# A change to a kernel

A Trainium2 kernel in raw Bass. Each change is traced through the code before it is run; then its result is given, and at the end why.

## The inputs

From the reference program:

~~~python
D_MODEL = 1024
BATCH = 1
SEQ = 512
DEPTH = 1
HEAD_DIM = 64
N_HEADS_NSA = 8
N_KV_NSA = 2
GROUP_NSA = N_HEADS_NSA // N_KV_NSA
N_HEADS_DIL = 8
ROPE_THETA = 500000.0
ROPE_DIM = HEAD_DIM // 4
CMP_BLOCK = 32
CMP_STRIDE = 16
CMP_HIDDEN = 256
SLC_BLOCK = 64
SLC_TOPK = 16
WIN_NSA = 512
DIL_CONFIGS = ((128, 1), (512, 4), (2048, 16))
BAND_BLOCK = 128
SLC_CHUNK = 64
N_EXPERTS = 32
TOP_K = 4
D_FF = D_MODEL
SWIGLU_LIMIT = 7.0
SWIGLU_ALPHA = 1.702
RMS_EPS = 1e-6
NEG_INF = -1e30
FORCE_SCORE = 1e9
Q_NSA = N_HEADS_NSA * HEAD_DIM
KV_NSA = N_KV_NSA * HEAD_DIM
Q_DIL = N_HEADS_DIL * HEAD_DIM
MIX_WIDTH = Q_NSA + Q_DIL
IN_WIDTHS = (Q_NSA, KV_NSA, KV_NSA, KV_NSA, KV_NSA, KV_NSA, KV_NSA, 3 * N_HEADS_NSA, Q_DIL, Q_DIL, Q_DIL)
IN_WIDTH = sum(IN_WIDTHS)
IN_SPLITS = tuple(int(s) for s in np.cumsum(IN_WIDTHS)[:-1])
SCALE = HEAD_DIM ** -0.5
kernel_name = "hybrid_nsa_dilated_moe_layer"
_drawn_inputs = setup_inputs
def setup_inputs(seed: int = 0) -> dict:
    key = jax.random.key(seed)
    ks = jax.random.split(key, 26)
    f32 = jnp.float32
    L = DEPTH
    def nrm(k, shape, scale):
        return jax.random.normal(k, shape, f32) * scale
    def gain(k, shape):
        return 1.0 + 0.05 * jax.random.normal(k, shape, f32)
    start = jax.random.randint(ks[2], (BATCH, 1), 0, 2048, jnp.int32)
    return {
        "x": nrm(ks[0], (BATCH, SEQ, D_MODEL), 1.0),
        "c": nrm(ks[1], (BATCH, D_MODEL), 1.0),
        "positions": start + jnp.arange(SEQ, dtype=jnp.int32)[None, :],
        "w_ada": nrm(ks[3], (L, D_MODEL, 6 * D_MODEL), D_MODEL ** -0.5),
        "b_ada": nrm(ks[4], (L, 6 * D_MODEL), 0.02),
        "g_pre_mix": gain(ks[5], (L, D_MODEL)),
        "g_post_mix": gain(ks[6], (L, D_MODEL)),
        "g_pre_ffn": gain(ks[7], (L, D_MODEL)),
        "g_post_ffn": gain(ks[8], (L, D_MODEL)),
        "w_in": nrm(ks[9], (L, D_MODEL, IN_WIDTH), D_MODEL ** -0.5),
        "cmp_pos": nrm(ks[10], (L, CMP_BLOCK, HEAD_DIM), 0.1),
        "w_cmp_k1": nrm(ks[11], (L, CMP_BLOCK * HEAD_DIM, CMP_HIDDEN), (CMP_BLOCK * HEAD_DIM) ** -0.5),
        "w_cmp_k2": nrm(ks[12], (L, CMP_HIDDEN, HEAD_DIM), CMP_HIDDEN ** -0.5),
        "w_cmp_v1": nrm(ks[13], (L, CMP_BLOCK * HEAD_DIM, CMP_HIDDEN), (CMP_BLOCK * HEAD_DIM) ** -0.5),
        "w_cmp_v2": nrm(ks[14], (L, CMP_HIDDEN, HEAD_DIM), CMP_HIDDEN ** -0.5),
        "g_out_nsa": gain(ks[15], (L, Q_NSA)),
        "g_out_dil": gain(ks[16], (L, Q_DIL)),
        "w_o": nrm(ks[17], (L, MIX_WIDTH, D_MODEL), MIX_WIDTH ** -0.5),
        "w_router": nrm(ks[18], (L, D_MODEL, N_EXPERTS), D_MODEL ** -0.5),
        "b_router": nrm(ks[19], (L, N_EXPERTS), 0.01),
        "w_up": nrm(ks[20], (L, N_EXPERTS, D_MODEL, 2 * D_FF), D_MODEL ** -0.5),
        "b_up": nrm(ks[21], (L, N_EXPERTS, 2 * D_FF), 0.02),
        "w_down": nrm(ks[22], (L, N_EXPERTS, D_FF, D_MODEL), D_FF ** -0.5),
        "b_down": nrm(ks[23], (L, N_EXPERTS, D_MODEL), 0.02),
    }
def setup_inputs(seed=0):
    import zlib
    import numpy as np
    out = dict(_drawn_inputs(seed))
    spreads = {}
    factors = {'b_up': 6.024, 'b_down': 8.0}
    for name, (base, spread) in spreads.items():
        noise = np.random.default_rng([zlib.crc32(name.encode()), seed]).standard_normal(out[name].shape)
        drawn = base * np.exp(spread * noise) if base else spread * noise
        out[name] = __import__('jax').numpy.asarray(drawn.astype(out[name].dtype))
    for name, factor in factors.items():
        out[name] = (out[name] * factor).astype(out[name].dtype)
    return out
~~~

## The kernel

This version passes the check below. Parts that the changes do not touch are left out, as marked.

~~~python
from contextlib import ExitStack
import numpy as np
import concourse.bass as bass
from concourse import mybir
ALU = mybir.AluOpType
ACT = mybir.ActivationFunctionType
AX = mybir.AxisListType
F32 = mybir.dt.float32
BF16 = mybir.dt.bfloat16
I32 = mybir.dt.int32
U32 = mybir.dt.uint32
P = 128
SEQ = 512
D = 1024
NT = SEQ // P
KT = D // P
HD = 64
N_EXP = 32
TOP_K = 4
DFF = 1024
EPS = 1e-6
# ... lines 22 to 26 left out
N_SLC, N_WIN, N_DIL = 0, 1, 2
MAGIC = 12582912.0
MAX_CH = 98
C_ID, C_QUART, C_KEEP = 0, 128, 130
C_TRI, C_MB, C_MULT, C_CM, C_CV, C_US, C_INVF, C_SEL4 = 130, 258, 770, 1282, 1410, 1538, 1666, 1674
C_PCOL, C_TOK, C_KEYC, C_THIRD, C_ORD, C_KEYR, C_I96, C_ALL = 1675, 1676, 1677, 1678, 1679, 1680, 1712, 1812
def order_of_ranks():
    turn = [11, 8, 27, 0, 10, 29, 3, 12, 17, 2, 15, 23, 9, 7, 22, 6, 20, 1, 14, 25, 26, 4, 13, 21, 28, 19, 5, 18, 16, 24]
    place = [0, 1] + [0] * (N_EXP - 2)
# ... lines 36 to 46 left out
        mult = (dist >= 0) * ((dist <= 128).astype(int) + (dist % 4 == 0) + (dist % 16 == 0))
# ... lines 48 to 68 left out
def hybrid_layer(nc, a, out):
# ... lines 70 to 82 left out
    with ExitStack() as ctx:
        W_ALL = 53200
        arena = ctx.enter_context(nc.sbuf_tensor("arena", [P, W_ALL], F32))
        ps = ctx.enter_context(nc.psum_tensor("ps", [P, 8, 512], F32))
# ... lines 87 to 98 left out
        def bc(ap, axis, n):
            v = ap.unsqueeze(axis)
            shape = list(v.shape)
            shape[axis] = n
            return v.broadcast_to(shape)
# ... lines 104 to 112 left out
        yrows = take(26624, NT, D)
        kc = take(26624, 4, SEQ)
        blk = take(30720, 16, 4, 32)
        hT = take(32768, KT, SEQ)
        xs = take(36864, NT, D)
# ... lines 118 to 123 left out
        oT = hT
# ... lines 125 to 137 left out
        ident = ck[:, C_ID:C_ID + P]
        bsel = put(3, 4, SLOTS, dt=BF16)
        ab2 = put(16)
# ... lines 141 to 143 left out
        gidx_all, slot_i, gk = put(MAX_CH, dt=I32), put(16, dt=I32), put(NT, TOP_K)
# ... lines 145 to 161 left out
        def const(at, n):
            return cf[:, at - C_KEEP:at - C_KEEP + n]
# ... lines 164 to 168 left out
        R_AT = cur[0]
        pbuf = put(4, 512)
# ... lines 171 to 177 left out
        brow = put(32)
        st, orstd = put(6, 8), put(8)
        wr, ones_f = put(KT, 32), put(P)
# ... lines 181 to 189 left out
        lg = take(R_AT, NT, 32)
        top8, idx8 = take(R_AT + 128, NT, 8), take(R_AT + 160, NT, 8, dt=U32)
        eidx = take(R_AT + 192, NT, TOP_K)
        onehot = take(R_AT + 256, 16, 32)
        maskb = take(R_AT + 768, NT, 32, dt=BF16)
# ... lines 195 to 207 left out
        xn2 = yrows
# ... lines 209 to 211 left out
        RING = [(("ada", n), n % 2) for n in range(4)] + [(("in", 0), 0)] + \
# ... lines 213 to 216 left out
               [(("c1", 0), 0), (("wo", 0), 0), (("wo", 1), 1)]
        at_ring = {item: n for n, (item, slot) in enumerate(RING)}
        IN_COLS = [(0, 512), (512, 1024), (1024, 1304), (1304, 1816), (1816, 2328), (2328, 2840)]
        def ring_view(n):
            (kind, m), slot = RING[n]
            v = ring[slot]
            if kind == "c1":
                return v.rearrange("p (m n) -> p m n", n=256)
            w = IN_COLS[m][1] - IN_COLS[m][0] if kind == "in" else 512
            return v[:, 0:KT * w].rearrange("p (k n) -> p k n", n=w)
# ... lines 227 to 234 left out
        consts_in, x_in, vec_in, c_in, pos_in, w2_in, bias_in, wr_in, wv_in = [
            sem(n) for n in ("consts_in", "x_in", "vec_in", "c_in", "pos_in", "w2_in", "bias_in", "wr_in",
# ... lines 237 to 244 left out
        sumsq, ms_ready, root_ready = [sem(n) for n in ("sumsq", "ms_ready", "root_ready")]
        xn_ready, tile_tr, ev_dve, ev_act = [sem(n) for n in ("xn_ready", "tile_tr", "ev_dve", "ev_act")]
        pj_ps, pj_ev, roped, tg_ps, tg_ev, ab_ready = [
            sem(n) for n in ("pj_ps", "pj_ev", "roped", "tg_ps", "tg_ev", "ab_ready")]
# ... lines 249 to 257 left out
        sq_added, osum_ps, orstd_ready, y_nsa, y_sum, yg_ready = [
            sem(n) for n in ("sq_added", "osum_ps", "orstd_ready", "y_nsa", "y_sum", "yg_ready")]
        diag_ready, diag_ps, wo_ps, x2_ready, x2_out, xn2_out, logit_ps, mask_ready, count_ps, ctab_ready = [
            sem(n) for n in ("diag_ready", "diag_ps", "wo_ps", "x2_ready", "x2_out", "xn2_out", "logit_ps",
                             "mask_ready", "count_ps", "ctab_ready")]
        gx_in, gx_out = sem("gx_in"), sem("gx_out")
        tile_in = [[sem(f"tile_in{par}{n}") for n in range(6)] for par in range(2)]
        tile_used = [sem(f"tile_used{n}") for n in range(6)]
# ... lines 266 to 272 stand in the diff
            sem(n) for n in ("pick_ready", "pick_ps", "idx_ready", "gathered", "xg_turned", "xgT_ready")]
        glu_ready, sig_ready, act_ready, y_ready, turn = [
            sem(n) for n in ("glu_ready", "sig_ready", "act_ready", "y_ready", "pool_turn")]
        actT_ready = [sem("actT_ready0"), sem("actT_ready1")]
# ... lines 277 to 281 left out
        fin_pool, fin_dve = sem("fin_pool"), sem("fin_dve")
        PJ = {n: NT * n for n in range(6)}
        GROUPS = [("qraw", j) for j in range(4)] + [("qrot", j) for j in range(4)] + \
# ... lines 285 to 292 stand in the diff
        block = ctx.enter_context(nc.Block())
        @block.sync
        def _(sp):
            sp.dma_start(ck, consts[:, 0:C_KEEP]).then_inc(consts_in, 16)
            sp.dma_start(cf, consts[:, C_KEEP:C_ALL]).then_inc(consts_in, 16)
            sp.dma_start(cvec[:, :], c_d.rearrange("a (p j) -> (a p) j", j=KT)).then_inc(c_in, 16)
            vecs = [("b_ada", 48), ("g_pre_mix", 8), ("g_post_mix", 8), ("g_pre_ffn", 8), ("g_post_ffn", 8),
                    ("g_out_nsa", 4), ("g_out_dil", 4)]
            row = 0
            for name, n in vecs:
                sp.dma_start(vr[row:row + n, :], a[name].rearrange("l (r q) -> (l r) q", q=P)).then_inc(vec_in, 16)
                row += n
            by_place = a["b_ada"][:, 3 * D:5 * D].rearrange("l (z p j) -> p (l z) j", z=2, p=P)
            sp.dma_start(vp[:, 0:2, :], by_place, allow_slow_non_contiguous=True).then_inc(wr_in, 16)
            sp.dma_start(vp[:, 2, :], a["g_pre_ffn"].rearrange("l (p j) -> p (l j)", p=P),
                         allow_slow_non_contiguous=True).then_inc(wr_in, 16)
            sp.dma_start(cposr, a["cmp_pos"][0].rearrange("(m s) d -> m (s d)", s=2)).then_inc(vec_in, 16)
            for i in range(NT):
                sp.dma_start(xs[:, i, :], x_d[i * P:(i + 1) * P, :]).then_inc(x_in, 16)
                if i == 0:
                    sp.dma_start(posi[:, :], pos_d.rearrange("a (i p) -> p (a i)", p=P),
                                 allow_slow_non_contiguous=True).then_inc(pos_in, 16)
                    sp.dma_start(brow[:, :], a["b_router"].broadcast_to([P, 32])).then_inc(wr_in, 16)
# ... lines 316 to 322 stand in the diff
                    slot_used(before_in_slot(n)[-1])
                if kind == "ada":
                    src = w_ada[:, :, m * 512:(m + 1) * 512]
                elif kind == "in":
                    src = w_in[:, :, IN_COLS[m][0]:IN_COLS[m][1]]
                elif kind == "c1":
# ... lines 329 to 332 left out
                if (kind, m) == ("in", 1):
# ... lines 334 to 337 left out
                    sp.dma_start(wr[:, :, :], a["w_router"][0].rearrange("(p k) e -> p k e", p=P)).then_inc(wr_in, 16)
                if (kind, m) == ("in", 5):
                    sp.wait_ge(gb_sb, 2)
                    sp.dma_start(gbf_d, gbf[0:1, :]).then_inc(gbf_out, 16)
                if (kind, m) == ("in", 3):
# ... lines 343 to 346 left out
            def load_tile(n, par, e):
                part = w_up[n] if n < 4 else w_dn[n - 4]
                src = part[:, bass.ds(e, 1)] if not isinstance(e, int) else part[:, e:e + 1]
                sp.dma_start(take((6 * par + n) * TILE, TILE), src.rearrange("p e n -> p (e n)"))\
                  .then_inc(tile_in[par][n], 16)
# ... lines 352 to 356 left out
            for n in range(4):
                part = fill[:, 13 * n:min(13 * n + 13, fill.shape[1])]
                sp.dma_start(part, bc(zero, 1, part.shape[1])).then_inc(written[n], 16)
            sp.wait_ge(osum_ps, 1)
            load_tile(0, 0, 0)
# ... lines 362 to 386 stand in the diff
            load_bias(1, 1)
            sp.wait_ge(idx_ready, 1)
            sp.wait_ge(ctab_ready, 1)
            load_tile(4, 1, 1)
            load_tile(5, 1, 1)
# ... lines 392 to 394 left out
            def load_expert(q, b4):
# ... lines 396 to 399 left out
                for n in range(6):
                    sp.wait_ge(tile_used[n], used)
                    load_tile(n, par, e)
# ... lines 403 to 412 left out
            sp.dma_start(gbf_fin, gbf_d.broadcast_to([P, D])).then_inc(x2_back, 16)
# ... lines 414 to 421 left out
        def _(pool):
            pool.dma_start(bias_f[:, 0:2 * D], a["b_up"][0]).then_inc(bias_in, 16)
            pool.dma_start(bias_f[:, 2 * D:3 * D], a["b_down"][0]).then_inc(bias_in, 16)
# ... lines 425 to 429 left out
            pool.tensor_copy(identb, ident).then_inc(bconst, 1)
            for dst, at, n in ((trib, C_TRI, P), (usb, C_US, P), (mb_b, C_MB, 512), (cm_b, C_CM, P),
                               (expb[:, 0:1], C_PCOL, 1)):
                pool.tensor_copy(dst, const(at, n)).then_inc(bconst, 1)
            pool.tensor_copy(ordb, const(C_ORD, 1).broadcast_to([P, 32])).then_inc(bconst, 1)
            pool.tensor_scalar(bsel.rearrange("p y g s -> p (y g) s"), bc(const(C_I96, 12), 2, SLOTS),
                               const(C_THIRD, 1), None, ALU.is_equal).then_inc(bconst, 1)
# ... lines 437 to 468 left out
            for i in range(NT):
                pool.tensor_scalar(repl[0:32, i].rearrange("p (g s) -> p g s", g=4), bc(ident[0:32, 0:32], 1, 4),
# ... lines 471 to 496 left out
            for i in range(NT):
                for k in range(TOP_K):
                    n = TOP_K * i + k
                    pool.indirect_dma_start(yg[i][k], None, y_d, bass.IndirectOffsetOnAxis(slot_i[:, n:n + 1], 0))\
                        .then_inc(fin_in[i] if k < TOP_K - 1 else fin_last[i], 16)
# ... lines 502 to 506 left out
        def _(act_e):
            def root(norm):
                act_e.wait_ge(ms_ready, norm + 1)
# ... lines 510 to 516 stand in the diff
            act_e.wait_ge(c_in, 16)
            act_e.activation(ctmp[:, 0, :], cvec, ACT.Exp, scale=-1.0).then_inc(silu_e, 1)
            act_e.wait_ge(trig_in, 1)
            act_e.activation(trig, rk, ACT.Sin).then_inc(trig_ready, 1)
            act_e.wait_ge(x_in, 16 * NT)
            for i in range(NT):
                act_e.activation(xn[:, i, :], xs[:, i, :], ACT.Square, accum_out=st[:, 0, i:i + 1])\
                    .then_inc(sumsq, 1)
            root(NORM_X)
            def tile_evac(base, dst, ab):
                for kt in range(1, KT, 2):
                    act_e.wait_ge(tile_tr, base + kt + 1)
                    act_e.activation(dst[:, kt, :], ps[:, kt % 4, :], ACT.Identity, bias=ab[1][:, kt:kt + 1] if ab[1]
                                     is not None else 0.0, scale=ab[0][:, kt:kt + 1]).then_inc(ev_act, 1)
            act_e.wait_ge(ab_ready, 1)
            tile_evac(TILE_H, hT, (ab1[:, 0:8], ab1[:, 8:16]))
            def proj_evac(n):
                for i in range(NT):
# ... lines 535 to 539 left out
                    if n == 0 or n == 3 or n == 4:
# ... lines 541 to 544 left out
                        act_e.activation(stage[1 if n == 4 else 0][:, i, :], b, ACT.Copy).then_inc(pj_ev, 1)
                    elif n == 1:
                        if i == 0:
                            act_e.wait_ge(bias_split, 5)
                        for dup in range(2):
                            act_e.activation(kdup[:, i, :, dup, :], b[:, 0:384].rearrange("p (g d) -> p g d", d=HD),
                                             ACT.Copy)
                        act_e.activation(v_slc[:, i, :], b[:, 384:512], ACT.Copy).then_inc(pj_ev, 1)
                    elif n == 2:
                        for dup in range(2):
                            act_e.activation(
                                stage[1][:, i, 0:256].rearrange("p (g u d) -> p g u d", g=2, u=2)[:, :, dup, :],
                                b[:, 0:128].rearrange("p (g d) -> p g d", d=HD), ACT.Copy)
                        act_e.activation(v_win[:, i, :], b[:, 128:256], ACT.Copy)
                        act_e.activation(sg[:, i, :], b[:, 256:280], ACT.Exp, scale=-1.0).then_inc(pj_ev, 1)
                    else:
                        act_e.activation(v_dil[:, i, :], b, ACT.Copy).then_inc(pj_ev, 1)
            def gelu(i):
                if i == 2:
                    act_e.wait_ge(hid_u, 1)
                    act_e.activation(gel_u, ps[:, 3, 0:256], ACT.Copy).then_inc(gel_in, 1)
                    act_e.wait_ge(gel_in, 2)
                    act_e.activation(gel_e, gel_t, ACT.Exp, scale=-2.0 * float(np.sqrt(2.0 / np.pi)))\
# ... lines 568 to 572 left out
            def exps(u):
# ... lines 574 to 578 left out
                for h in range(2):
                    n = 2 * u + h
                    ins = act_e.activation(probs[:, u % 4, h, 0:w], ps[:, u % 2 * 2 + h, 0:w], ACT.Exp,
                                           bias=negm[:, n:n + 1],
                                           accum_out=lsum[:, n:n + 1] if ty != N_DIL else None)
                ins.then_inc(exp_done, 1)
            def scale_first(u):
                act_e.wait_ge(scl_ready, u + 1)
                pb = probs[:, u % 4, 0, 0:P * (units[u][2] + 1)]
                act_e.activation(pb, pb, ACT.Copy, scale=scl[:, u % 4, 0:1]).then_inc(scaled_act, 1)
            def pair_squares(pr):
# ... lines 590 to 592 left out
                act_e.activation(osq[:, pr, :], ps[:, 6 + pr % 2, :], ACT.Square).then_inc(o_sq, 1)
# ... lines 594 to 598 left out
            for u, (ty, pr, i) in enumerate(units):
                if ty == N_DIL:
# ... lines 601 to 603 left out
                    act_e.activation(pT[:, u % 2, :, 0:w], ps[:, 4:6, 0:w], ACT.Copy).then_inc(pt_act, 1)
                if u + 2 < UNITS:
                    scale_first(u + 2)
                if u + 3 < UNITS:
                    exps(u + 3)
                if u - 2 in pair_last:
# ... lines 610 to 631 stand in the diff
            act_e.wait_ge(ctab_ready, 1)
            total = act_e.value_load(ctab[0:1, FIRST + N_EXP:FIRST + N_EXP + 1], min_val=1, max_val=MAX_CH - 3)
            with act_e.Fori(0, (total + 3) // 4) as four:
                for n in range(4):
                    c = four * 4 + n
                    for y in range(2):
                        act_e.wait_ge(glu_ready, c * 2 + y + 1)
                        act_e.activation(sw_s[:, y], sw_g[:, y], ACT.Sigmoid, scale=ALPHA).then_inc(sig_ready, 1)
# ... lines 640 to 642 left out
                    act_e.activation(ybuf[:, n], ps[:, 5, 0:256], ACT.Copy).then_inc(y_ready, 1)
# ... lines 644 to 647 left out
            act_e.activation(fin[:, 16:17], gk[:, 0, 0:1], ACT.Sqrt)
            for i in range(NT):
                act_e.wait_ge(fin_in[i], 48)
# ... lines 651 to 657 stand in the diff
            links = [0]
            def link(ins):
                links[0] += 1
                ins.then_inc(chain, 1)
# ... lines 662 to 672 stand in the diff
                link(v.tensor_scalar(t, t, -0.5, 1.5, ALU.mult, ALU.add))
                link(v.tensor_tensor(r, r, t, ALU.mult))
            link(v.memset(kcT, 0.0))
            link(v.memset(st[:, :, :], 1.0))
            v.wait_ge(silu_e, 1)
            link(v.tensor_scalar(ctmp[:, 1, :], ctmp[:, 0, :], 1.0, None, ALU.add))
            link(v.reciprocal(ctmp[:, 2, :], ctmp[:, 1, :]))
            link(v.tensor_tensor(cvec, cvec, ctmp[:, 2, :], ALU.mult))
            v.tensor_copy(silu_c, bc(cvec, 2, 32)).then_inc(silu_ready, 1)
# ... lines 682 to 684 left out
            link(v.tensor_tensor(ang, bc(posf, 2, 8), bc(const(C_INVF, 8), 1, NT), ALU.mult))
            C1, C2 = 6.28125, 0.00193500518798828125
            C3 = 2.0 * np.pi - C1 - C2
            for w, quarter in ((0, 0.0), (1, 0.25)):
                k = rk[:, w]
                link(v.tensor_scalar(k, ang, 1.0 / (2.0 * np.pi), quarter, ALU.mult, ALU.add))
                link(v.tensor_scalar(k, k, MAGIC, MAGIC, ALU.add, ALU.subtract))
# ... lines 692 to 704 left out
            rstd(NORM_X, 4, D)
            for i in range(NT):
                v.tensor_scalar(xn[:, i, :], xs[:, i, :], st[:, 3, i:i + 1], None, ALU.mult).then_inc(xn_ready, 1)
# ... lines 708 to 722 left out
            v.tensor_copy(ab1[:, 8:16], modc[:, 0:8]).then_inc(ab_ready, 1)
            v.wait_ge(ab_ready, 1)
            def tile_evac(base, dst, ab):
                for kt in range(0, KT, 2):
                    v.wait_ge(tile_tr, base + kt + 1)
                    v.tensor_scalar(dst[:, kt, :], ps[:, kt % 4, :], ab[0][:, kt:kt + 1],
                                    ab[1][:, kt:kt + 1] if ab[1] is not None else None, ALU.mult,
                                    ALU.add if ab[1] is not None else ALU.bypass).then_inc(ev_dve, 1)
# ... lines 731 to 743 left out
            def group_evac(g):
                kind, j = GROUPS[g]
# ... lines 746 to 760 left out
            def gain_rows(m, half, n):
                if n:
                    v.wait_ge(diag_ps, n)
                for q in range(4):
                    kt = 4 * half + q
                    col = (16, 40)[m] + kt
# ... lines 767 to 769 left out
                v.tensor_copy((gbm, gbf)[m][:, half * 512:(half + 1) * 512], ps[:, 2, :]).then_inc(gb_sb, 1)
# ... lines 771 to 797 left out
            v.wait_ge(wr_in, 64)
# ... lines 799 to 806 left out
            v.tensor_copy(ab2[:, 8:16], modc[:, 24:32]).then_inc(ab_ready, 1)
# ... lines 808 to 846 left out
            v.tensor_tensor(p_view, s_view, bc(m32, 2, 32), ALU.add).then_inc(sc_in, 1)
# ... lines 848 to 853 left out
            def sums(u):
# ... lines 855 to 857 left out
                if ty == N_DIL:
                    for h in range(2):
                        pb = probs[:, u % 4, h, 0:P * (i + 1)]
                        ins = v.tensor_tensor_reduce(pb, pb, const(C_MULT + (3 - i) * P, (i + 1) * P), 1.0, 0.0,
# ... lines 862 to 867 left out
                if ty == N_DIL:
                    v.reciprocal(dst, ls).then_inc(scl_ready, 1)
                else:
                    link(v.reciprocal(dst, ls))
# ... lines 872 to 881 left out
            def pair_out(pr):
                v.wait_ge(pv_done, pair_end(pr))
                v.tensor_scalar(oT[:, pr, :], ps[:, 6 + pr % 2, :], vt[:, 80 + pr:81 + pr], None, ALU.mult)\
                    .then_inc(o_ev, 1)
            def compressed_probs():
                v.wait_ge(sc_exp, 1)
                link(v.tensor_reduce(l32, p_view, AX.X, ALU.add))
                link(v.reciprocal(l32, l32))
                link(v.tensor_tensor(sc8[:, 2], sc8[:, 1], sg4[:, :, :, 0], ALU.mult))
                link(v.tensor_tensor(p_view, p_view, bc(g32, 2, 32), ALU.mult))
                valid = const(C_CV, P).rearrange("p (i c) -> p i c", c=32)
                p4 = p_cmp.rearrange("p i (h c) -> p i h c", c=32)
                v.tensor_tensor(p4, p4, bc(valid, 2, 8), ALU.mult).then_inc(pc_ready, 1)
# ... lines 895 to 900 left out
            sums(0)
            row_max(2)
            compressed_probs()
            sums(1)
            for u in range(UNITS):
# ... lines 906 to 908 left out
                if u + 2 < UNITS:
                    sums(u + 2)
                if u + 3 < UNITS:
                    row_max(u + 3)
# ... lines 913 to 961 stand in the diff
                                   op0=ALU.mult, op1=ALU.add)
            link(v.scalar_tensor_tensor(out=key_c, in0=each, scalar=32.0, in1=const(C_KEYC, 1)[0:32],
                                        op0=ALU.mult, op1=ALU.add))
            v.tensor_scalar(above, key_r, key_c, None, ALU.is_lt).then_inc(order_sb, 1)
            link(v.tensor_scalar(nch_c, each, 1.0 / SLOTS, (SLOTS - 1.0) / SLOTS - 0.5 + 0.5 / SLOTS,
                                 ALU.mult, ALU.add))
            link(v.tensor_scalar(nch_c, nch_c, MAGIC, MAGIC, ALU.add, ALU.subtract))
            v.wait_ge(order_ps, RANK)
            v.tensor_scalar(at_rank, ps[0:32, 7, 0:32], const(C_PCOL, 1)[0:32], None, ALU.is_equal)\
                .then_inc(order_sb, 1)
            v.tensor_scalar(nch_b, nch_c.broadcast_to([32, P]), 1.0, None, ALU.max)
            v.wait_ge(order_ps, POS)
            link(v.tensor_copy(pos_c, ps[0:32, 7, 64:65]))
            v.tensor_scalar(later, ps[0:32, 7, 32:64], pos_c, None, ALU.is_gt).then_inc(order_sb, 1)
            v.tensor_scalar(at_pos, const(C_I96, 32)[0:32], pos_c, None, ALU.is_equal)
            v.tensor_scalar(before_pos[:, 0:33], const(C_I96, 33)[0:32], pos_c, None, ALU.is_gt)\
                .then_inc(order_sb, 1)
            v.wait_ge(order_ps, OFF)
            link(v.tensor_scalar(off, ps[:, 7, 96:128], float(SLOTS), None, ALU.mult))
            link(v.tensor_tensor(flat_e, ps[:, 5, 0:P].rearrange("p (i e) -> p i e", e=32), bc(off, 1, NT), ALU.add))
            link(v.tensor_tensor(prod.rearrange("p (i k) e -> p i k e", k=TOP_K), oh4, bc(flat_e, 2, TOP_K), ALU.mult))
            link(v.tensor_reduce(flatk, prod, AX.X, ALU.add))
            link(v.tensor_scalar(chunk_of, flatk, 1.0 / SLOTS, 0.5 / SLOTS - 0.5, ALU.mult, ALU.add))
            link(v.tensor_scalar(chunk_of, chunk_of, MAGIC, MAGIC, ALU.add, ALU.subtract))
            link(v.tensor_tensor(in_chunk, bc(const(C_I96, MAX_CH), 1, 16), bc(chunk_of, 2, MAX_CH), ALU.is_equal))
            link(v.scalar_tensor_tensor(out=slot_of, in0=chunk_of, scalar=-float(SLOTS), in1=flatk, op0=ALU.mult,
                                        op1=ALU.add))
            v.tensor_tensor(in_slot, bc(const(C_I96, SLOTS), 1, 16), bc(slot_of, 2, SLOTS), ALU.is_equal)
            v.tensor_scalar(tok_chunk, in_chunk, const(C_TOK, 1), None, ALU.mult).then_inc(pick_ready, 1)
            v.tensor_copy(slot_i, flatk)
            v.wait_ge(gx_out, 1)
            link(v.tensor_reduce(gsum, gk, AX.X, ALU.add))
            link(v.reciprocal(gsum, gsum))
            v.tensor_tensor(gk, gk, bc(gsum, 2, TOP_K), ALU.mult)
            v.wait_ge(order_ps, TABLES)
            v.tensor_copy(ctab, ps[0:1, 4, 0:97]).then_inc(ctab_ready, 1)
            v.wait_ge(pick_ps, 1)
            v.tensor_copy(picked, ps[0:32, 3, 0:NT * MAX_CH].rearrange("p (i c) -> p i c", c=MAX_CH))\
                .then_inc(picked_sb, 1)
            v.wait_ge(spread_ps, 1)
            v.tensor_scalar(gidx_all, ps[:, 2, 0:MAX_CH], ck[:, C_QUART:C_QUART + 1], None, ALU.add)\
                .then_inc(idx_ready, 1)
            def turn_rows(step):
                rows = xg_in.rearrange("p (r j) -> p j r", j=KT)
                v.transpose(turned, rows).then_inc(xg_turned, 1)
            def spread(step):
                step(v.tensor_tensor(turned, turned, bc(ab2[:, 0:8], 2, SLOTS), ALU.mult))
            def shift_rows():
                v.tensor_tensor(xgT, turned, bc(ab2[:, 8:16], 2, SLOTS), ALU.add).then_inc(xgT_ready, 1)
# ... lines 1011 to 1055 left out
            for i in range(NT):
                acc, ms, r, t = yg[i][0], fin[:, 4 + i:5 + i], fin[:, 8 + i:9 + i], fin[:, 12 + i:13 + i]
                v.wait_ge(first_term, i + 1)
                for k in range(1, TOP_K):
                    if k == TOP_K - 1:
                        v.wait_ge(fin_last[i], 16)
                    ins = v.scalar_tensor_tensor(out=acc, in0=yg[i][k], scalar=gk[:, i, k:k + 1], in1=acc,
                                                 op0=ALU.mult, op1=ALU.add)
                    if k < TOP_K - 1:
# ... lines 1065 to 1073 stand in the diff
                tstep(v.tensor_scalar(t, t, -0.5, 1.5, ALU.mult, ALU.add))
                tstep(v.tensor_tensor(r, r, t, ALU.mult))
                v.wait_ge(x2_back, 32)
# ... lines 1077 to 1081 left out
        def _(pe):
            pe.wait_ge(consts_in, 32)
            pe.wait_ge(vec_in, 16 * 8)
            pe.transpose(ps[:, 7, 0:88], vr, ident[0:88, 0:88])
            pe.transpose(ps[:, 7, 128:144], cposr, ident[0:16, 0:16]).then_inc(vt_ps, 1)
            pe.wait_ge(silu_ready, 1)
            def arrived(item):
                n = at_ring[item]
                pe.wait_ge(ring_in[RING[n][1]], 16 * (len(before_in_slot(n)) + 1))
                return ring_view(n)
            def ada(n):
                w = arrived(("ada", n))
                if n:
                    pe.wait_ge(row_sb, n)
                for j in range(KT):
# ... lines 1097 to 1100 left out
            def ada_t(n):
                pe.wait_ge(row_sb, n + 1)
                if 6 <= n < 10:
                    at, rows = (24, 32)[n // 8], slice(64 * (n % 2), 64 * (n % 2) + 64)
                    for j in range(KT):
                        ins = pe.matmul(ps[rows, 3, at + j:at + j + 1], mrow[:, n % 2, j:512:KT], const(C_SEL4, 1),
                                        start=True, stop=True)
                else:
                    for q in range(4):
                        ins = pe.matmul(ps[:, 3, 4 * n + q:4 * n + q + 1], mrow[:, n % 2, q * P:(q + 1) * P],
                                        const(C_SEL4, 1), start=True, stop=True)
# ... lines 1112 to 1117 left out
            def turn_tiles(base, src, ready, count, strided=False):
                for kt in range(KT):
                    if kt >= 4:
                        pe.wait_ge((ev_dve, ev_act)[kt % 2], (base + kt - 4) // 2 + 1)
                    for i in range(NT):
                        if kt == 0:
                            pe.wait_ge(ready, count(i))
                        cols = slice(kt, D, KT) if strided else slice(kt * P, (kt + 1) * P)
                        ins = pe.transpose(ps[:, kt % 4, i * P:(i + 1) * P], src[:, i, cols], ident)
                    ins.then_inc(tile_tr, 1)
            pe.wait_ge(modc_sb, 1)
            turn_tiles(TILE_H, xn, xn_ready, lambda i: i + 1)
            pe.wait_ge(ev_dve, 4)
            pe.wait_ge(ev_act, 4)
# ... lines 1132 to 1149 left out
            def turn_group(g):
                kind, j = GROUPS[g]
# ... lines 1152 to 1258 left out
            def turn(u):
# ... lines 1260 to 1263 left out
                for h in range(2):
                    for kb in range(units[u][2] + 1):
                        cols = slice(kb * P, (kb + 1) * P)
                        ins = pe.transpose(ps[:, 4 + h, cols], probs[:, u % 4, h, cols], ident)
                ins.then_inc(tr_done, 1)
            def turn_compressed(g):
# ... lines 1270 to 1272 left out
                for i in range(NT):
                    ins = pe.transpose(ps[:, 7, i * P:(i + 1) * P], p_cmp[:, i, g * P:(g + 1) * P], ident)
# ... lines 1275 to 1316 left out
            def square_sums():
                pe.wait_ge(sq_added, 6)
                for grp in range(2):
                    for i in range(NT):
# ... lines 1321 to 1354 stand in the diff
                              start=(j == 0), stop=(j == i))
            for i in range(NT):
                pe.matmul(ps[:, 6, 0:32], onesb, maskb[:, i, :], start=(i == 0), stop=(i == NT - 1))
            for i in range(NT):
                ins = pe.matmul(ps[0:32, 6, 32:33], maskb[:, i, :], onesb[:, 0:1], start=(i == 0), stop=(i == NT - 1))
            ins.then_inc(count_ps, 1)
            pe.wait_ge(order_sb, ABOVE)
            pe.matmul(ps[0:32, 7, 0:32], onesb[0:32, 0:32], above, start=True, stop=True).then_inc(order_ps, 1)
            pe.wait_ge(order_sb, AT_RANK)
            pe.matmul(ps[0:32, 7, 64:65], at_rank, ordb[0:32, 0:1], start=True, stop=True)
            pe.matmul(ps[0:32, 7, 32:64], ordb[0:32, 0:32], at_rank, start=True, stop=True).then_inc(order_ps, 1)
            pe.wait_ge(order_sb, LATER)
            pe.matmul(ps[:, 7, 96:128], nch_b, later, start=True, stop=True).then_inc(order_ps, 1)
            pe.wait_ge(order_sb, TABLES)
            pe.matmul(ps[0:1, 4, ORD:ORD + 32], expb[0:32, 0:1], at_pos, start=True, stop=True)
            pe.matmul(ps[0:1, 4, NCH:NCH + 32], nch_b[:, 0:1], at_pos, start=True, stop=True)
            pe.matmul(ps[0:1, 4, FIRST:FIRST + 33], nch_b[:, 0:1], before_pos[:, 0:33], start=True, stop=True)\
                .then_inc(order_ps, 1)
# ... lines 1373 to 1375 left out
            for i in range(1, NT):
                for k in range(TOP_K):
                    n = TOP_K * i + k
                    ins = pe.matmul(ps[0:32, 3, MAX_CH * i:MAX_CH * (i + 1)], in_slot[:, n, :], in_chunk[:, n, :],
                                    start=(k == 0), stop=(k == TOP_K - 1))
# ... lines 1381 to 1390 left out
            with nc.Fori(0, N_EXP // 4, engines=pe_only, hint_back_edge=True) as q4:
                for b4 in range(4):
# ... lines 1393 to 1396 left out
                    with pe.Fori(0, chunks) as j:
# ... lines 1398 to 1401 left out
                        for y in range(2):
                            for n in range(4):
                                pe.wait_ge(tile_in[par][n], loads)
                                for k in range(2):
                                    for g in range(4):
                                        at = y * D + 256 * g
# ... lines 1408 to 1448 left out
~~~

## The check

Each version is built for the chip and then run in the instruction-level simulator with its race detector on. The run must end, and the outputs must be finite and agree with the reference within bounds. A version can fail by a data race, a semaphore race, a deadlock, NaN or inf, wrong values, a read of memory that it has not written, or a refusal by the build. The simulator fills memory that was never written with NaN and refuses most reads of bytes that still belong to an earlier tile. The race detector takes semaphore waits and drains, with what follows from them, as order. Queue order serves between TensorE's matmuls and transposes, except in the row-tile case below; on another engine it does not order a compute instruction's write after an earlier compute instruction's read, whatever the distance. It also counts as data races, when nothing orders them, two engines on one PSUM bank and 32-partition quadrant, reads included; two matmuls from different row tiles of one tiling mode into one bank and quadrant; and two Pool instructions in which different Q7 cores both read or both write the same 16 partitions, the cores being counted from each operand's start partition. A wait on an engine's compute instruction covers its earlier compute instructions. Most reads of SBUF or PSUM bytes last written under another tensor's name are refused, padding included.

## Change 1, to the kernel above

~~~diff
--- before.py
+++ after.py
@@ -266,7 +266,7 @@
         gbf_out, x2_back, idx_moved, act_turn, picked_sb, spread_ps = [
             sem(n) for n in ("gbf_out", "x2_back", "idx_moved", "act_turn", "picked_sb", "spread_ps")]
         order_sb, order_ps = [sem(n) for n in ("order_sb", "order_ps")]
-        ABOVE, AT_RANK, LATER, TABLES = 1, 2, 3, 4
+        SCALED, ABOVE, AT_RANK, LATER, TABLES = 1, 2, 3, 4, 5
         RANK, POS, OFF = 1, 2, 3
         biasw_in = [sem(f"biasw_in{n}") for n in range(4)]
         pick_ready, pick_ps, idx_ready, gathered, xg_turned, xgT_ready = [
@@ -285,8 +285,13 @@
                  [("dup", j) for j in range(6)] + [("kwin", j) for j in range(2)] + \
                  [("qdil", j) for j in range(4)] + [("kdil", j) for j in range(4)]
         at_group = {g: n for n, g in enumerate(GROUPS)}
-        NORM_X, NORM_O, NORM_Y, NORM_H = range(4)
-        SQ_BEFORE = [0, 4, 4, 12, 16]
+        NORM_X, NORM_O = range(2)
+        SQ_X, SQ_ALL = 4, 4 + 3 * NT
+        def y_norm(i):
+            return 3 + 2 * i, SQ_X + 3 * i + 2
+        def h_norm(i):
+            return 4 + 2 * i, SQ_X + 3 * i + 3
+        NORM_ALL = 2 + 2 * NT
         ORD, NCH, FIRST = 0, 32, 64
         TILE_H, TILE_2 = 0, 8
         BCONST = 12
@@ -316,7 +321,7 @@
             def slot_used(n):
                 kind, m = RING[n][0]
                 done, count = {"ada": (ada_ps, m + 1), "in": (pj_ps, NT * (m + 1)), "c1": (hid_u, 1),
-                               "wo": (wo_ps, 2 * NT * (m + 1))}[kind]
+                               "wo": (wo_ps, 2 * (2 * NT - 1 + m))}[kind]
                 sp.wait_ge(done, count)
             for n, ((kind, m), slot) in enumerate(RING):
                 if before_in_slot(n):
@@ -362,25 +367,25 @@
             load_tile(1, 0, 0)
             load_tile(4, 0, 0)
             load_tile(5, 0, 0)
-            slot_used(at_ring[("wo", 0)])
-            load_tile(2, 0, 0)
-            slot_used(at_ring[("wo", 1)])
-            load_tile(3, 0, 0)
             for i in range(NT):
                 sp.wait_ge(x2_ready, i + 1)
                 sp.dma_start(x2_d[i * P:(i + 1) * P, :], xs[:, i, :]).then_inc(x2_out, 16)
-            for i in range(NT):
                 sp.wait_ge(xn_ready, NT + i + 1)
                 sp.dma_start(xn2_d[4 * i * P:4 * (i + 1) * P, :].rearrange("(p h) n -> p (h n)", h=4), xn2[:, i, :])\
                   .then_inc(xn2_out, 16)
-            sp.wait_ge(tile_tr, 16)
+                if i == NT - 2:
+                    slot_used(at_ring[("wo", 0)])
+                    load_tile(2, 0, 0)
+                    slot_used(at_ring[("wo", 1)])
+                    load_tile(3, 0, 0)
+            sp.wait_ge(tile_tr, TILE_2 + 2 * NT)
             sp.wait_ge(x2_out, 16 * NT)
+            load_tile(3, 1, 1)
+            sp.wait_ge(logit_ps, NT + 1)
+            load_tile(2, 1, 1)
             sp.wait_ge(xn2_out, 16 * NT)
             load_tile(0, 1, 1)
             load_tile(1, 1, 1)
-            sp.wait_ge(logit_ps, 1)
-            load_tile(2, 1, 1)
-            load_tile(3, 1, 1)
             sp.wait_ge(bias_out, 144)
             sp.wait_ge(bconst, BCONST)
             load_bias(0, 0)
@@ -510,7 +515,7 @@
                 act_e.activation(st[:, 2, :], st[:, 1, :], ACT.Sqrt).then_inc(root_ready, 1)
                 if norm == NORM_O:
                     act_e.wait_ge(orstd_ready, 1)
-            junk = pbuf[:, 1, :]
+            junk = pbuf[:, 3, :]
             def square(src, col, before):
                 act_e.activation(junk, src, ACT.Square, accum_out=st[:, 0, col:col + 1]).then_inc(sumsq, 1)
                 act_e.wait_ge(sumsq, before + 1)
@@ -610,22 +615,24 @@
                     pair_squares(pair_last[u - 2])
             pair_squares(7)
             root(NORM_O)
-            for n in range(2):
-                for i in range(NT):
-                    act_e.wait_ge(wo_ps, 8 * n + i + 1)
-                    act_e.activation(yrows[:, i, 512 * n:512 * (n + 1)], ps[:, i, :], ACT.Copy,
-                                     scale=orstd[:, i:i + 1]).then_inc(y_nsa, 1)
-            for n in range(2):
-                for i in range(NT):
-                    act_e.wait_ge(y_sum, 4 * n + i + 1)
-                    square(yrows[:, i, 512 * n:512 * (n + 1)], 4 * n + i, SQ_BEFORE[NORM_Y] + 4 * n + i)
-            root(NORM_Y)
-            for i in range(NT):
+            def root_of(k, col):
+                act_e.wait_ge(ms_ready, k)
+                act_e.activation(st[:, 2, col:col + 1], st[:, 1, col:col + 1], ACT.Sqrt).then_inc(root_ready, 1)
+            for i in range(NT):
+                for n in range(2):
+                    t = 2 * i + n
+                    half = yrows[:, i, 512 * n:512 * (n + 1)]
+                    act_e.wait_ge(wo_ps, 2 * t + 1)
+                    act_e.activation(half, ps[:, t % 2 * 2, :], ACT.Copy, scale=orstd[:, i:i + 1]).then_inc(y_nsa, 1)
+                    act_e.wait_ge(y_sum, t + 1)
+                    square(half, 4 * n + i, SQ_X + 3 * i + n)
+                root_of(y_norm(i)[0], i)
                 act_e.wait_ge(x2_ready, i + 1)
-                act_e.activation(xn2[:, i, :], xs[:, i, :], ACT.Square, accum_out=st[:, 0, i:i + 1]).then_inc(sumsq, 1)
-            root(NORM_H)
-            act_e.wait_ge(ab_ready, 2)
-            tile_evac(TILE_2, hT, (ab2[:, 0:8], ab2[:, 8:16]))
+                act_e.activation(xn2[:, i, :], xs[:, i, :], ACT.Square, accum_out=st[:, 5, i:i + 1]).then_inc(sumsq, 1)
+                act_e.wait_ge(tile_tr, TILE_2 + 2 * i + 2)
+                act_e.activation(hT[:, 4:8, i * P:(i + 1) * P], ps[:, 5, :].rearrange("p (k q) -> p k q", q=P), ACT.Copy)\
+                    .then_inc(ev_act, 1)
+                root_of(h_norm(i)[0], 4 + i)
             act_e.wait_ge(gx_in, 1)
             act_e.activation(gk, gk, ACT.Exp).then_inc(gx_out, 1)
             act_e.activation(actT[:, 0, 0, 0:16], ab2, ACT.Sigmoid).then_inc(y_ready, 1)
@@ -651,7 +658,7 @@
                 act_e.activation(yg[i][0], yg[i][0], ACT.Copy, scale=gk[:, i, 0:1]).then_inc(first_term, 1)
                 act_e.wait_ge(y_tail, i + 1)
                 act_e.activation(fin_junk, yg[i][0], ACT.Square, accum_out=fin[:, i:i + 1]).then_inc(sumsq, 1)
-                act_e.wait_ge(ms_ready, 5 + i)
+                act_e.wait_ge(ms_ready, NORM_ALL + 1 + i)
                 act_e.activation(fin[:, 8 + i:9 + i], fin[:, 4 + i:5 + i], ACT.Sqrt).then_inc(root_ready, 1)
         @block.vector
         def _(v):
@@ -662,11 +669,22 @@
                 v.wait_ge(chain, links[0])
             def rstd(norm, n, width):
                 ss, ms, rt_, r, t = [st[:, row, 0:n] for row in range(5)]
-                v.wait_ge(sumsq, SQ_BEFORE[norm + 1])
-                if norm == NORM_Y:
-                    link(v.tensor_tensor(ss, ss, st[:, 0, n:2 * n], ALU.add))
+                v.wait_ge(sumsq, SQ_X)
                 v.tensor_scalar(ms, ss, 1.0 / width, EPS, ALU.mult, ALU.add).then_inc(ms_ready, 1)
                 v.wait_ge(root_ready, norm + 1)
+                link(v.reciprocal(r, rt_))
+                link(v.tensor_tensor(t, r, r, ALU.mult))
+                link(v.tensor_tensor(t, t, ms, ALU.mult))
+                link(v.tensor_scalar(t, t, -0.5, 1.5, ALU.mult, ALU.add))
+                link(v.tensor_tensor(r, r, t, ALU.mult))
+            def rstd_of(place, sums, col):
+                k, squares = place
+                ms, rt_, r, t = [st[:, row, col:col + 1] for row in range(1, 5)]
+                v.wait_ge(sumsq, squares)
+                if len(sums) == 2:
+                    link(v.tensor_tensor(sums[0], sums[0], sums[1], ALU.add))
+                v.tensor_scalar(ms, sums[0], 1.0 / D, EPS, ALU.mult, ALU.add).then_inc(ms_ready, 1)
+                v.wait_ge(root_ready, k)
                 link(v.reciprocal(r, rt_))
                 link(v.tensor_tensor(t, r, r, ALU.mult))
                 link(v.tensor_tensor(t, t, ms, ALU.mult))
@@ -913,49 +931,56 @@
                 if u - 2 in pair_last:
                     pair_out(pair_last[u - 2])
             pair_out(7)
+            v.wait_ge(logit_ps, 1)
+            v.wait_ge(wr_in, 64)
+            v.tensor_tensor(brow, brow, ps[:, 4, 0:32], ALU.add)
+            v.tensor_tensor(wr, wr, bc(ab2[:, 0:8], 2, 32), ALU.mult).then_inc(order_sb, 1)
             v.wait_ge(osum_ps, 1)
             link(v.tensor_copy(st[:, 0, :], ps[:, 7, 0:8]))
             rstd(NORM_O, 8, 512)
             v.tensor_copy(orstd, st[:, 3, :]).then_inc(orstd_ready, 1)
             v.wait_ge(orstd_ready, 1)
-            for n in range(2):
-                for i in range(NT):
-                    v.wait_ge(wo_ps, 8 * n + 4 + i + 1)
-                    v.wait_ge(y_nsa, 4 * n + i + 1)
+            def route(i):
+                v.wait_ge(logit_ps, i + 2)
+                link(v.scalar_tensor_tensor(out=lg[:, i, :], in0=ps[:, 6, 32 * i:32 * (i + 1)], scalar=st[:, 3, 4 + i:5 + i],
+                                            in1=brow, op0=ALU.mult, op1=ALU.add))
+                link(v.max(top8[:, i, :], lg[:, i, :]))
+                link(v.max_index(idx8[:, i, :], top8[:, i, :], lg[:, i, :]))
+                ins = v.tensor_tensor(gk[:, i, :], top8[:, i, 0:TOP_K], top8[:, i, 0:1].broadcast_to([P, TOP_K]),
+                                      ALU.subtract)
+                if i == NT - 1:
+                    ins.then_inc(gx_in, 1)
+                link(v.tensor_copy(eidx[:, i, :], idx8[:, i, 0:TOP_K]))
+                mine = onehot[:, TOP_K * i:TOP_K * (i + 1), :]
+                link(v.tensor_tensor(mine, bc(const(C_I96, 32), 1, TOP_K), bc(eidx[:, i, :], 2, 32), ALU.is_equal))
+                with nc.allow_low_precision("sums of zeros and ones are exact"):
+                    v.tensor_reduce(maskb[:, i, :], mine.rearrange("p k e -> p e k"), AX.X, ALU.add)\
+                        .then_inc(mask_ready, 1)
+            oh4 = onehot.rearrange("p (i k) e -> p i k e", k=TOP_K)
+            for i in range(NT):
+                for n in range(2):
+                    t = 2 * i + n
+                    v.wait_ge(wo_ps, 2 * t + 2)
+                    v.wait_ge(y_nsa, t + 1)
                     y = yrows[:, i, 512 * n:512 * (n + 1)]
-                    v.scalar_tensor_tensor(out=y, in0=ps[:, 4 + i, :], scalar=orstd[:, 4 + i:5 + i], in1=y,
+                    v.scalar_tensor_tensor(out=y, in0=ps[:, t % 2 * 2 + 1, :], scalar=orstd[:, 4 + i:5 + i], in1=y,
                                            op0=ALU.mult, op1=ALU.add).then_inc(y_sum, 1)
-                    v.wait_ge(y_sum, 4 * n + i + 1)
+                    v.wait_ge(y_sum, t + 1)
                     v.tensor_tensor(ygain[i // 2][:, i % 2, 512 * n:512 * (n + 1)], y,
                                     gbm[:, 512 * n:512 * (n + 1)], ALU.mult).then_inc(yg_ready, 1)
-            rstd(NORM_Y, 4, D)
-            v.wait_ge(yg_ready, 2 * NT)
-            for i in range(NT):
+                rstd_of(y_norm(i), (st[:, 0, i:i + 1], st[:, 0, 4 + i:5 + i]), i)
+                v.wait_ge(yg_ready, 2 * (i + 1))
                 v.scalar_tensor_tensor(out=xs[:, i, :], in0=ygain[i // 2][:, i % 2, :], scalar=st[:, 3, i:i + 1],
                                        in1=xs[:, i, :], op0=ALU.mult, op1=ALU.add).then_inc(x2_ready, 1)
-            v.wait_ge(x2_ready, NT)
-            rstd(NORM_H, 4, D)
-            for i in range(NT):
-                v.tensor_scalar(xn2[:, i, :], xs[:, i, :], st[:, 3, i:i + 1], None, ALU.mult).then_inc(xn_ready, 1)
-            tile_evac(TILE_2, hT, (ab2[:, 0:8], ab2[:, 8:16]))
-            v.wait_ge(logit_ps, 1)
-            v.wait_ge(wr_in, 64)
-            link(v.tensor_tensor(lg, ps[:, 4, 0:P].rearrange("p (i e) -> p i e", e=32), bc(brow, 1, NT), ALU.add))
-            for i in range(NT):
-                ins = v.max(top8[:, i, :], lg[:, i, :])
-            link(ins)
-            for i in range(NT):
-                ins = v.max_index(idx8[:, i, :], top8[:, i, :], lg[:, i, :])
-            link(ins)
-            v.tensor_tensor(gk, top8[:, :, 0:TOP_K], top8[:, :, 0:1].broadcast_to([P, NT, TOP_K]), ALU.subtract)\
-                .then_inc(gx_in, 1)
-            link(v.tensor_copy(eidx, idx8[:, :, 0:TOP_K]))
-            link(v.tensor_tensor(onehot, bc(const(C_I96, 32), 1, 16),
-                                 bc(eidx.rearrange("p i k -> p (i k)"), 2, 32), ALU.is_equal))
-            oh4 = onehot.rearrange("p (i k) e -> p i k e", k=TOP_K)
-            with nc.allow_low_precision("sums of zeros and ones are exact"):
-                v.tensor_reduce(maskb, onehot.rearrange("p (i k) e -> p i e k", k=TOP_K), AX.X, ALU.add)\
-                    .then_inc(mask_ready, 1)
+                if i:
+                    route(i - 1)
+                v.wait_ge(tile_tr, TILE_2 + 2 * i + 1)
+                v.tensor_copy(hT[:, 0:4, i * P:(i + 1) * P], ps[:, 4, :].rearrange("p (k q) -> p k q", q=P))\
+                    .then_inc(ev_dve, 1)
+                rstd_of(h_norm(i), (st[:, 5, i:i + 1],), 4 + i)
+                v.wait_ge(x2_ready, i + 1)
+                v.tensor_scalar(xn2[:, i, :], xs[:, i, :], st[:, 3, 4 + i:5 + i], None, ALU.mult).then_inc(xn_ready, 1)
+            route(NT - 1)
             v.wait_ge(count_ps, 1)
             each = ps[0:32, 6, 32:33]
             v.scalar_tensor_tensor(out=key_r, in0=ps[0:32, 6, 0:32], scalar=32.0, in1=const(C_KEYR, 32)[0:32],
@@ -1065,9 +1090,9 @@
                         tstep(ins)
                 ins.then_inc(y_tail, 1)
                 v.wait_ge(y_tail, i + 1)
-                v.wait_ge(sumsq, SQ_BEFORE[4] + 1 + i)
+                v.wait_ge(sumsq, SQ_ALL + 1 + i)
                 v.tensor_scalar(ms, fin[:, i:i + 1], 1.0 / D, EPS, ALU.mult, ALU.add).then_inc(ms_ready, 1)
-                v.wait_ge(root_ready, 5 + i)
+                v.wait_ge(root_ready, NORM_ALL + 1 + i)
                 tstep(v.reciprocal(r, r))
                 tstep(v.tensor_tensor(t, r, r, ALU.mult))
                 tstep(v.tensor_tensor(t, t, ms, ALU.mult))
@@ -1321,34 +1346,51 @@
                         ins = pe.matmul(ps[:, 7, grp * 4 + i:grp * 4 + i + 1], osq[:, grp * 4, i * P:(i + 1) * P],
                                         ones_f[:, 0:1], start=True, stop=True)
                 ins.then_inc(osum_ps, 1)
+            pe.wait_ge(wr_in, 64)
+            pe.wait_ge(ab_ready, 2)
+            for kt in range(KT):
+                ins = pe.matmul(ps[:, 4, 0:32], ab2[:, 8 + kt:9 + kt].broadcast_to([P, P]), wr[:, kt, :],
+                                start=(kt == 0), stop=(kt == KT - 1))
+            ins.then_inc(logit_ps, 1)
+            def turn_x2(i):
+                pe.wait_ge(x2_ready, i + 1)
+                if i:
+                    pe.wait_ge(ev_dve, 4 + i)
+                    pe.wait_ge(ev_act, 4 + i)
+                else:
+                    pe.wait_ge(order_sb, SCALED)
+                for half in range(2):
+                    for k in range(4):
+                        ins = pe.transpose(ps[:, 4 + half, k * P:(k + 1) * P], xs[:, i, 4 * half + k:D:KT], ident)
+                    ins.then_inc(tile_tr, 1)
+            def logits(i):
+                pe.wait_ge(ev_dve, 5 + i)
+                pe.wait_ge(ev_act, 5 + i)
+                for kt in range(KT):
+                    ins = pe.matmul(ps[:, 6, 32 * i:32 * (i + 1)], hT[:, kt, i * P:(i + 1) * P], wr[:, kt, :],
+                                    start=(kt == 0), stop=(kt == KT - 1))
+                ins.then_inc(logit_ps, 1)
             pe.wait_ge(o_sq, 8)
             pe.wait_ge(o_ev, 8)
-            for n in range(2):
-                w = arrived(("wo", n))
-                for grp in range(2):
-                    for i in range(NT):
-                        if n:
-                            pe.wait_ge((y_nsa, y_sum)[grp], i + 1)
-                        elif grp == 0 and i == 2:
-                            square_sums()
-                        elif grp and i == 3:
-                            pe.wait_ge(orstd_ready, 1)
+            wo = [arrived(("wo", n)) for n in range(2)]
+            for i in range(NT):
+                for n in range(2):
+                    t = 2 * i + n
+                    for grp in range(2):
+                        if t >= 2:
+                            pe.wait_ge((y_nsa, y_sum)[grp], t - 1)
                         for j in range(4):
                             kt = grp * 4 + j
-                            ins = pe.matmul(ps[:, 4 * grp + i, :], oT[:, kt, i * P:(i + 1) * P], w[:, kt, :],
+                            ins = pe.matmul(ps[:, t % 2 * 2 + grp, :], oT[:, kt, i * P:(i + 1) * P], wo[n][:, kt, :],
                                             start=(j == 0), stop=(j == 3))
                         ins.then_inc(wo_ps, 1)
-            pe.wait_ge(x2_ready, NT)
-            turn_tiles(TILE_2, xn2, xn_ready, lambda i: NT + i + 1, strided=True)
-            pe.wait_ge(ev_dve, 8)
-            pe.wait_ge(ev_act, 8)
-            pe.wait_ge(wr_in, 64)
-            for i in range(NT):
-                for kt in range(KT):
-                    ins = pe.matmul(ps[:, 4, 32 * i:32 * (i + 1)], hT[:, kt, i * P:(i + 1) * P], wr[:, kt, :],
-                                    start=(kt == 0), stop=(kt == KT - 1))
-            ins.then_inc(logit_ps, 1)
-            pe.wait_ge(mask_ready, 1)
+                        if t == 0 and grp == 0:
+                            square_sums()
+                    if i:
+                        (turn_x2, logits)[n](i - 1)
+            turn_x2(NT - 1)
+            logits(NT - 1)
+            pe.wait_ge(mask_ready, NT)
             for i in range(NT):
                 for j in range(i + 1):
                     pe.matmul(ps[:, 5, 32 * i:32 * (i + 1)], usb if j == i else onesb, maskb[:, j, :],
~~~

### Trace

1. The diff, hunk by hunk.
 - Order constants: `SCALED` is inserted, so ABOVE..TABLES become 2..5, while RANK, POS, OFF stay 1, 2, 3.
 - Norm constants become per-tile functions.
 - SP: a new count for ring slot wo, interleaved x2/xn2 stores, and loads of tiles 2 and 3 (par 0) and 3, 2, 0, 1 (par 1) moved.
 - ACT: `junk` moves to `pbuf[:, 3]`. Copies come from banks 0/2, then squares, and bank 5 goes into hT[4:8]. The final norm counts change.
 - DVE: `rstd` is changed, `rstd_of` is new, brow/wr are folded in place, `route(i)` reads bank 6, and bank 4 goes into hT[0:4]. The tail counts change.
 - PE: a bias matmul into bank 4, `turn_x2` into banks 4/5, `logits` into bank 6, wo in banks 0-3, and `mask_ready` waited to NT.

2. Ring count for wo. wo_ps gets one increment per (t, grp), 16 in all. wo0 is last read at t=6, whose grp 1 makes 14 = 2*(7+0). wo1 is last read at t=7, making 16 = 2*(7+1). Both counts are exact. At i=2 SP waits for 14 and 16. PE reaches those through y_nsa/y_sum of at least 6 and turn_x2(2), none of which needs SP's later work.

3. Par 1 loads. An expert's w_up is 16384 fp32 words per partition over 4 tiles, which fits TILE = 4096. Tile 9 then starts at 36864 (xs) and tile 8 at 32768 (hT). xs is overwritten after tile_tr 16 (PE), x2_out 64 (DMA) and xn_ready 8, which DVE signals after its sumsq wait on ACT's square. hT is overwritten after logit_ps 5, and the count is 1 + 4 = 5. yrows is overwritten after xn2_out 64. Closed.

4. oT is hT. Does the evacuation of tile i overwrite something wo still reads? wo for tile i reads only columns i*P..(i+1)*P. The writers of those columns wait for tile_tr 9+2i or 10+2i, raised by transposes queued after all of tile i's wo matmuls. TensorE completes in program order per the Trainium skill's TensorE page. No overlap remains.

5. Norm semaphores. sumsq: 4 for X, then per tile 3i+1, 3i+2 (halves) and 3i+3 (x2), each above 4. `square(half, ..., SQ_X + 3*i + n)` waits for 5+3i+n, which is its own count. y_norm(0) = (3, 6) and h_norm(0) = (4, 7). y_norm(3) = (9, 15) and h_norm(3) = (10, 16). SQ_ALL = 16 and NORM_ALL = 10. ms_ready and root_ready have 2 increments before these and alternate y, h, so all counts match. st columns i and 4+i are separate, st row 5 holds the x2 squares, and ACT starts on st row 0 only after orstd_ready.

6. In-place wr and brow. PE reads wr and ab2 for the bias, then raises logit_ps. DVE waits for it before `v.tensor_tensor(wr, wr, ...)`. PE had waited for ab_ready 2, so DVE's own earlier ab2 writes are ordered by transitivity. wr_in is 2 vp + brow + wr = 64. The broadcast fp32 column as stationary operand gives sum b*wr in every row. Raw x2 times scaled wr, times rstd, plus brow is the same logit algebraically. turn_x2(0) rewrites bank 4 only after `order_sb >= SCALED`, the increment that follows DVE's read of bank 4.

7. Banks in the pipeline. wo at t=2 waits y_nsa and y_sum at 1, freeing banks 0 and 1. At t=7 both are waited to 6, freeing t=5's banks 2 and 3. turn_x2(i) waits ev_dve and ev_act 4+i, so banks 4 and 5 are free. Could DVE read bank 6 in route(i-1) while PE writes logits(i)? logits(i) waits for ev_dve 5+i, and that copy sits after route(i-1) on DVE with its `link` waits. route(3) precedes the count matmuls through mask_ready 4. No collision.

8. Can the interleaving lock? DVE in iteration i waits logit_ps i+1 for route(i-1). PE issues logits(i-1) after wo(i,1), which needs y_sum 2i, supplied by DVE's iteration up to tile i half 0 (t=2i gives more) and earlier. turn_x2(i-1) needs x2_ready i, from iteration i-1. For i=1: wo t=2 needs 1, turn_x2(0) needs x2_ready 1, t=3 needs 2, logits(0) needs ev 5 of both engines. All are supplied.

9. junk. It occupies R_AT+1536..2048. lg, top8, idx8, eidx, onehot and maskb end at R_AT+832, so interleaved routing no longer meets it.

10. Order semaphores, order_sb. Increments: wr scaling 1, `above` 2, at_rank 3, later 4, before_pos 5. PE waits for ABOVE=2, AT_RANK=3, LATER=4, TABLES=5. These match.

11. Order semaphores, order_ps. Increments on PE: the `above` matmul 1, the `at_rank` pair 2, the `later` matmul 3, the FIRST table matmul 4. DVE waits for RANK=1, POS=2, OFF=3, then `v.wait_ge(order_ps, TABLES)`. TABLES served both semaphores when it was 4. It is now 5, and this wait is unchanged. Could an omitted line supply a fifth increment? RANK, POS and OFF still match the first three, so none comes earlier. After the tables, three omitted lines precede the pick matmuls with their own `pick_ps`, and no name for a fifth order_ps value exists. The printed code tops out at 4.

12. Consequence. DVE stops at that wait, so ctab_ready is never raised. SP stops at `sp.wait_ge(ctab_ready, 1)` and ACT before its value_load. DVE never reaches `picked` or gidx_all, so idx_ready stays 0 as well. Nothing else raises order_ps, so the stop is permanent.

13. Weighing. Steps 2 to 9 leave no race, bad read or wrong count in the new pipeline. Step 11 is certain on every schedule: the shift of TABLES for order_sb also moved a wait on order_ps that has only four increments. The forecast is that the run stalls after routing, before any expert work.

Verdict before the run: it deadlocks (chance of passing: 3 in 100).

### Result

The version deadlocked.

~~~text
DeadlockException: Deadlock detected!
simulate(): machine quiescent with 12 timeline(s) still parked — deadlock:
  The program has branches, so an instruction said to be still to come may never run.
  Core 0: DVE is stuck at I-2669 (TensorCopy, kernel.py:1022): order_ps (Sem212) is 4 and must be >= 5. Everything found on this core that adds to it has run; PE I-4701 (Matmult, kernel.py:1413) is the last in program order.
  Core 0: PL is stuck at I-761 (TensorCopy, kernel.py:484): idx_ready (Sem219) is 0 and must be >= 1. DVE I-2673 (TensorScalarPtr, kernel.py:1027) would add 1, but comes 2 instructions after I-2669, where DVE is stuck.
  Core 0: PE is stuck at I-4732 (EventSemaphore, just before kernel.py:1427): picked_sb (Sem209) is 0 and must be >= 1. DVE I-2671 (TensorCopy, kernel.py:1024) would add 1, but comes 1 instruction after I-2669, where DVE is stuck.
  Core 0: SP is stuck 
~~~

## Trying a fix

Step 11 found this. The message shows DVE at the `TensorCopy` behind `v.wait_ge(order_ps, TABLES)`: `order_ps` is 4, the wait wants 5, and PE's last increment has run. `idx_ready` 0 and `picked_sb` 0 follow from it. The printed message is cut at SP. A repair needs a separate count of 4 for `order_ps`.

~~~diff
--- before.py
+++ after.py
@@ -268,5 +268,5 @@
         order_sb, order_ps = [sem(n) for n in ("order_sb", "order_ps")]
         SCALED, ABOVE, AT_RANK, LATER, TABLES = 1, 2, 3, 4, 5
-        RANK, POS, OFF = 1, 2, 3
+        RANK, POS, OFF, TABLES_PS = 1, 2, 3, 4
         biasw_in = [sem(f"biasw_in{n}") for n in range(4)]
         pick_ready, pick_ps, idx_ready, gathered, xg_turned, xgT_ready = [
@@ -1019,5 +1019,5 @@
             link(v.reciprocal(gsum, gsum))
             v.tensor_tensor(gk, gk, bc(gsum, 2, TOP_K), ALU.mult)
-            v.wait_ge(order_ps, TABLES)
+            v.wait_ge(order_ps, TABLES_PS)
             v.tensor_copy(ctab, ps[0:1, 4, 0:97]).then_inc(ctab_ready, 1)
             v.wait_ge(pick_ps, 1)
~~~

PE raises `order_ps` to 4 with the `FIRST` matmul, after all three table matmuls, so DVE then reads finished tables and raises `ctab_ready`, `picked_sb` and `idx_ready`. `order_sb` keeps its five counts, so PE's own wait for `TABLES` stays right. The patch adds no increment and no storage. What remains is a fault the stop hid, in the moved weight loads, the tail's counts or the values; the printed counts there add up, so a pass is likely. Chance of passing: 87 in 100.

The patched version passed the check.

The pass confirms that the last table matmul's count of 4 was the missing value, and that the check finds nothing else wrong in the full run; it was not run on a chip. The patch cures the fault: DVE still waits for the tables, nothing is over-ordered, and the whole change is kept, including the `wr` scaling and the interleaved tiles.

## Why change 1 failed

The rule comes from the code: a wait for more than the sum of a semaphore's increments never ends, whatever the order of events. Before the change one name, `TABLES` = 4, fitted both semaphores by coincidence, and that value made DVE wait for the last matmul of the row copied to `ctab`. The Trainium skill's page on debugging hangs lists unsatisfiable semaphore waits as a cause of hangs, so a chip would hang too (not run).

The trace in hindsight. The forecast was right, and step 11 decided it. One detail is false. Step 12 says "SP stops at `sp.wait_ge(ctab_ready, 1)`", but the printed SP code has `sp.wait_ge(idx_ready, 1)` just before it, and the same step finds that `idx_ready` stays 0, so SP would park there if it gets that far. Step 11 leaned on three left-out PE lines; the message settles that they add nothing to `order_ps`. The patched version keeps the new pipeline, and its pass agrees with the judgement of step 13 that the new pipeline holds no race, bad read or wrong count that the check would find.

To carry over. When a change inserts a value into a list of named semaphore counts, find every wait that uses each shifted name and recount the increments of the semaphore it actually waits on, since one name may serve two semaphores.
